# A change to a kernel

A Trainium2 kernel in raw Bass. Each change is traced through the code before it is run; then its result is given, and at the end why.

## The inputs

From the reference program:

~~~python
D_MODEL = 1024
BATCH = 1
SEQ = 512
DEPTH = 1
HEAD_DIM = 128
MIX_WIDTH = D_MODEL
GDN_WIDTH = MIX_WIDTH // 2
RET_WIDTH = MIX_WIDTH - GDN_WIDTH
GDN_HEADS = GDN_WIDTH // HEAD_DIM
RET_HEADS = RET_WIDTH // HEAD_DIM
SHORT_CONV = 4
FFN_CONV = 3
D_FF = ((8 * D_MODEL // 3 + 255) // 256) * 256
CHUNK = 64
RET_ROPE_BASE = 10000.0
EPS = 1e-6
IN_SPLITS = (GDN_WIDTH, GDN_WIDTH, GDN_WIDTH, GDN_WIDTH, GDN_HEADS, GDN_HEADS,
             RET_WIDTH, RET_WIDTH, RET_WIDTH, RET_WIDTH)
IN_COLS = 4 * GDN_WIDTH + 2 * GDN_HEADS + 4 * RET_WIDTH
DEPTH_2 = 2
HEAD_DIM_2 = 64
Q_HEADS = 8
KV_HEADS = 2
GROUP = Q_HEADS // KV_HEADS
ATTN_WIDTH = Q_HEADS * HEAD_DIM_2
KV_WIDTH = KV_HEADS * HEAD_DIM_2
WINDOW = 128
BLOCK = 128
POOL_WIDTH = D_MODEL - ATTN_WIDTH
POOL_WINDOWS = (2, 4, 8, 16)
POOL_GROUPS = len(POOL_WINDOWS)
POOL_GC = POOL_WIDTH // POOL_GROUPS
EVEN_IN = ATTN_WIDTH + 2 * KV_WIDTH + ATTN_WIDTH + POOL_WIDTH + POOL_WIDTH
CONV_WIDTH = D_MODEL
CONV_K = 31
def setup_inputs(seed=0):
    out = dict(first_inputs(seed))
    for name, value in second_inputs(seed + 1).items():
        if name != "x":
            out[name + "_2"] = value
    return out
def setup_inputs(seed=0):
    import zlib
    import numpy as np
    out = dict(_drawn_inputs(seed))
    spreads = {}
    factors = {'gdn_norm_w': 4.504, 'mlp_norm_w': 2.939, 'a_sinks_2': 3.802, 'c_ln_b_2': 4.766}
    for name, (base, spread) in spreads.items():
        noise = np.random.default_rng([zlib.crc32(name.encode()), seed]).standard_normal(out[name].shape)
        drawn = base * np.exp(spread * noise) if base else spread * noise
        out[name] = __import__('jax').numpy.asarray(drawn.astype(out[name].dtype))
    for name, factor in factors.items():
        out[name] = (out[name] * factor).astype(out[name].dtype)
    return out
~~~

## The kernel

This version passes the check below. Parts that the changes do not touch are left out, as marked.

~~~python
import math
from contextlib import ExitStack
import numpy as np
import concourse.bass as bass
from concourse import mybir
P = 128
S = 512
D = 1024
KT = D // P
NB = S // P
H = 4
GW = H * P
# ... lines 13 to 31 left out
MUL, ADD, SUB = ALU.mult, ALU.add, ALU.subtract
# ... lines 33 to 48 left out
              (1, 0, 0, 4), (1, 0, 4, 4), (1, 1, 0, 4), (1, 1, 4, 2), (1, 1, 6, 2),
              (2, 0, 0, 2), (2, 0, 2, 2), (2, 0, 4, 2), (2, 1, 0, 2), (2, 1, 2, 2), (2, 1, 4, 2))
FILL = {1: 0, 2: 1, 3: 2, 5: 3, 6: 4, 7: 5, 8: 6}
TAP_PHASES = 4
TAP_STEPS = 8
HEAD = TAP_PHASES * (TAP_STEPS - 1)
GPW = S + HEAD
CONV_AFTER = {2 * k + 4: k for k in range(KT)}
SHIFT_AFTER = 8
SQUARES_AT = {11: (0, 1), 13: (2, 3), 15: (4,), 17: (5,), 19: (6, 7)}
SUMS_AFTER = 20
REST_BANK = [4, 5, 4, 5, 6, 7, 4, 5]
RET_GAP = [21, 22, 23, 24]
DECAYED_AT = [20, 21, 23, 25]
ROTATED_AT = {16: (16,), 17: (17,), 18: (18,), 19: (19,), 21: (20,), 22: (21, 22), 23: (21, 23)}
BK = 8
LEVEL_AT = {21: 2, 22: 3, 23: 4, 24: 5}
FIRST_LEVEL = min(LEVEL_AT.values())
SILU_AT = {3: [0], 4: [1], 5: [2], 6: [3], 7: [4], 8: [5], 9: [6], 10: [7], 11: [8, 9], 12: [10, 11]}
T_AT = min(LEVEL_AT)
QUADS = (U1, U2, U6, U7)
WIDE = (12, U8, U8 + 4)
def unit_half(n):
    for q in QUADS:
        if 0 <= n - 2 * q < 8:
            return q + (n - 2 * q) % 4, (n - 2 * q) // 4
    return n // 2, n % 2
def halves_when_done(u):
    for q in QUADS:
        if 0 <= u - q < 4:
            return 2 * q + 5 + u - q
    for q in WIDE:
        if 0 <= u - q < 4:
            return 2 * q + 8
    return 2 * u + 2
def wide(u):
    return any(0 <= u - q < 4 for q in WIDE)
def split_when_free(p):
    if p == U5 // 2:
        return 2 * U5 - 7
    return 4 * p - 2 if 2 * (p - 2) in QUADS else 4 * (p - 1)
def m7(n):
    return M7 + n + (1 if n > SHIFT_AFTER else 0)
def squares_before(st):
    return 8 * (st if st < 3 else st - 1)
def group(p):
    return p if 2 * p < U5 else p - U5 // 2 + U4 // 2 + DOWN_GROUPS
def slot(p):
    return group(p) % 2
def loads_of_group(r):
    n = 0
    for q in range(r % 2, r + 1, 2):
        n += 0 if q < 2 else 1 if q == 2 else 3 if group(U6 // 2) <= q < group(U7 // 2) else 2
    return n
def loads_before(p):
    return loads_of_group(group(p))
def down_half(n):
    if not 2 * U4 <= n < 2 * U5:
        return None
    j, r = divmod(n - 2 * U4, DOWN_HALVES)
    if j == 0:
        return 0, FIRST_PAIR[r][0], r
    return j, min(r // 4, 2), r % 4 if r < 8 else r - 8
def build(nc, a, const, out):
    ctx = ExitStack()
    with ctx:
        base = (nc.sbuf_base + 31) // 32 * 32
        def at(name, shape, dt, off):
            return nc.alloc_sbuf_tensor_at(name, shape, dt, offset=base + off)
        def sem(name):
            return ctx.enter_context(nc.semaphore(name))
        RAW = at("raw", [P, 2, KT, 256], F32, 0)
        WH = at("w_hi", [P, 4, 4, P], F32R, 16384)
        WL = at("w_lo", [P, 4, 4, P], F32R, 24576)
        XA = at("x_a", [P, KT, 2, S], F32R, 32768)
        AR = 65536
# ... lines 125 to 130 stand in the diff
        VEC = PAR[:, 0:NVEC]
        GCW = PAR[:, 88:136].rearrange("p (i t) -> p i t", i=4)
        MCW = PAR[:, 136:268].rearrange("p (i t) -> p i t", i=3)
        DCW = PAR[:, 272:520].rearrange("p (i t) -> p i t", i=CK)
        RCOL = at("rstd_col", [P, NB], F32, G + 7200)
        CB = at("const_bias", [P, 4], F32, G + 7232)
        KQ = at("kq", [P, H, 2, S], F32, AR)
        V = at("v", [P, H, S], F32, AR + 16384)
        RV = at("ret_v", [P, H, NB, P], F32, AR + 24576)
        XT = at("x_t", [P, KT, S], F32, AR + 16384)
# ... lines 141 to 146 stand in the diff
        DIAG = at("k_gram_diagonal", [P, NB * H, P], F32, AR + 65536)
        QSQ = at("q_sq_and_o_sq", [P, H, S], F32, AR + 112640)
        EB = at("eb", [P, NB * H, P], F32, AR + 65536)
        XZ = at("xz", [P, NB, H, P], F32, AR + 73728)
        LB = at("lb", [P, NB * H, P], F32, AR + 73728)
        RR = at("rr", [P, H, S], F32, AR + 73728)
        VB = at("vb", [P, H, P], F32, AR + 81920)
        KD = at("kd", [P, H, P], F32, AR + 86016)
        UU = at("uu", [P, H, P], F32, AR + 90112)
        QD = at("qd", [P, H, P], F32, AR + 92160)
        ST8 = at("state", [P, H, P], F32, AR + 94208)
        CS = at("cos_sin", [P, 2, S], F32, AR + 96256)
        DR = at("ret_decay", [P, H, S], F32, AR + 100352)
        RQ = at("rq", [P, 2, S], F32, AR + 108544)
        RK = at("rk", [P, 2, S], F32, AR + 112640)
        RS = at("ret_s", [P, NB, P], F32, AR + 116736)
        RKT = at("ret_k_by_token", [P, 3, P], F32, AR + 118784)
        RST = at("ret_state", [P, 3, P], F32, AR + 120320)
        RQX = at("ret_q_decayed", [P, 2, 3, P], F32, AR + 121856)
        SC = at("scratch", [P, 4, S], F32, AR + 124960)
        MASK = at("masks", [P, 3 * P + 6 * 64], F32, AR + 133152)
        AB = at("ab", [16, S], F32, AR + 136224)
        ABR = at("ab_raw", [P, KT, 8], F32, AR + 138272)
        SM = at("small", [P, 12, 16], F32, G + 7264)
        ABW = at("ab_hi_lo", [P, KT, 16], F32R, AR + 116736)
        ABT = SM[:, 0:2, :].rearrange("p a b -> p (a b)").rearrange("p (c e) -> p c e", e=8)
        UPPER = MASK[:, 0:P]
        LOWER = MASK[:, P:2 * P]
        BLOCK = MASK[:, 2 * P:3 * P]
        EYEB = MASK[:, 3 * P:3 * P + BK]
        BLOCK32 = MASK[:, 3 * P + BK:3 * P + BK + 32]
        DQ = at("blocks_cut", [P, NB * H, 32], F32, AR + 73728)
        DH = at("blocks_half", [P, NB * H, 16], F32, AR + 73728 + 2048)
        DB = at("blocks", [P, NB * H, BK], F32, AR + 73728 + 3072)
        XD = at("blocks_inv", [P, NB * H, BK], F32, AR + 73728 + 4096)
# ... lines 182 to 187 stand in the diff
        KBETA = SM[:, 9, :]
        KSSQ = SM[:, 10, :]
        GC = SM[:, 4, :]
        EGC = SM[:, 5, :]
        BEN = SM[:, 6, :]
        KDC = SM[:, 7, :]
        SPR = SM[:, 8, :]
        SPM = SM[:, 9, :]
        SPB = SM[:, 10, :]
        ALD = SM[:, 11, 0:8]
        RES = at("res", [P, KT, S], F32, AR)
        XB = at("x_b", [P, KT, 2, S], F32R, AR + 16384)
        ACTS = at("mlp_act", [P, FT, 2, S], F32R, AR + 49152)
        XT2 = at("x_t2", [P, KT, S], F32, AR + 96256)
        SQ2 = at("sq2", [P, 2, S], F32, AR + 69632)
        XS2 = at("x_sums2", [P, 4, 2, 256], F32R, 32768 + 24576)
        XS3 = at("x_sums3", [P, 4, 2, 256], F32R, AR + 28672)
        XS4 = at("x_sums4", [P, 4, 2, 256], F32R, AR + 36864)
        XSUM = (ACTS[:, 0:4, :, 256:512], XS2[:, :, :, :], XS3[:, :, :, :], XS4[:, :, :, :])
        WSUM = at("w_sums", [P, 2, 4, P], F32, AR + 45056)
        XF = at("x_sums_f", [P, 5, 4, 256], F32, 32768)
        YSUM = at("y_sums", [P, 2, 256], F32, AR + 26624)
        CF = at("conv_f", [P, 4, S], F32, 32768 + 8256)
        PRODF = at("prod_f", [P, 2, S], F32, 32768 + 16448)
        SQ4B = at("sq4b", [P, 2, S], F32, AR + 16384)
        SQW = at("sq_weighted", [P, 2, S], F32, AR + 20480)
        ACCW = at("acc_weighted", [P, S], F32, AR + 24576)
        RFIN = at("rstd_final", [P, S], F32, AR + 26624)
        A3 = AR + 49152
        QS = at("q_s", [P, 4, S], F32, A3)
        KS = at("k_s", [P, S], F32, A3 + 8192)
        VS = at("v_s", [P, NB, P], F32, A3 + 10240)
        GA = at("ga", [P, 4, S], F32, A3 + 12288)
        GB = at("gb", [P, 4, S], F32, A3 + 20480)
        PL = at("pooled", [P, 4, S], F32, A3 + 28672)
        ALI = at("alibi", [P, QH, 256], F32, A3 + 36864)
        SB = at("scores", [P, 2, 4, 256], F32, A3 + 45056)
        PTS = at("probs_t", [P, 4, 2, P], F32, A3 + 53248)
        MIXF = at("mix_f", [P, 8, S], F32, A3 + 57344)
        PW = at("pool_w", [P, 4, P], F32, A3 + 73728)
        UPD = at("u_pad", [P, 3, S + 16], F32, A3 + 75776)
        ITAB = at("inv_cnt", [P, 4, 16], F32, A3 + 82112)
        AS = at("att_small", [P, 8, 8], F32, A3 + 82368)
        SINK = at("sink", [P, QH], F32, A3 + 82624)
        SQ3 = at("sq3", [P, 2, S], F32, A3 + 82656)
        Y = at("y", [P, KT, S], F32, A3 + 57344)
        GLU = at("glu", [P, 2, S], F32, A3)
        GH = at("glu_hi", [P, 2, GPW], F32R, A3 + 4096)
        GL = at("glu_lo", [P, 2, GPW], F32R, A3 + 8416)
        DCWH = at("tap_hi", [P, 32, KT], F32R, A3 + 12736)
        DCWL = at("tap_lo", [P, 32, KT], F32R, A3 + 13760)
        EYE32 = at("eye32", [P, 32], F32, A3 + 14784)
        CV = at("conv", [P, KT, S], F32, A3 + 17344)
        SQ5 = at("sq5", [P, KT, S], F32, AR + 16384 + 16384)
        TW0 = at("tap_w0", [P, 2, TAP_STEPS, P], F32R, A3 + 17344 + 8192)
        LSQ = at("ln_sq", [P, 2, S], F32, A3 + 33728)
        GT3 = at("gate3", [P, KT, S], F32, A3 + 57344)
        TW = at("tap_w", [P, 4, 2, TAP_STEPS, P], F32R, AR + 16384)
        ABUF = at("a_buf", [P, 4, S], F32, A3 + 41920)
        CT = at("c_t", [P, 2, S], F32, A3 + 50112)
        REST = at("x_by_token", [P, NB, D], F32, A3)
        YTOK = at("y_by_token", [P, NB, D], F32, A3 + 57344)
        WPOST = at("post_w", [P, D], F32, A3 + 75776)
        PS = ctx.enter_context(nc.psum_tensor("ps", [P, 8, S], F32))
        MX = PS[:, 4:8, :]
        MEAN = CT[:, 0, :]
        RPOST = PS[:, 6, :]
        YT = [PS[:, b, :] for b in (5, 7, 5, 7, 5, 7, 5, 4)]
        IN_PSUM = 5
        PRE1_STAT = PS[:, 6, :]
        DSUM = SQ3[:, 0, :]
        SSUM = SQ3[:, 1, :]
        LOGVAR = LSQ[:, 0, :]
        OFFSUM = PS[:, 7, :]
        RLN = PS[:, 6, :]
        raw_in = [sem("raw_in0"), sem("raw_in1")]
# ... lines 264 to 287 left out
        gu_ready, osq_added = sem("gu_ready"), sem("o_and_q_squares_added")
# ... lines 289 to 338 left out
        def f32(ap):
            return ap.bitcast(F32)
# ... lines 341 to 344 left out
        def _(sp):
# ... lines 346 to 381 left out
            sp.dma_start(ALD[:, 0:4], a["gdn_a_log"][0].rearrange("(a n) -> a n", a=1)
                         .broadcast_to([P, 4])).then_inc(c2_in, 16)
            sp.dma_start(ALD[:, 4:8], a["gdn_dt_bias"][0].rearrange("(a n) -> a n", a=1)
                         .broadcast_to([P, 4])).then_inc(c2_in, 16)
# ... lines 386 to 422 left out
            for p in range(U5 // 2, U6 // 2):
# ... lines 424 to 433 left out
                if j == 1:
# ... lines 435 to 439 left out
                    sp.dma_start(SINK[:, :], a["a_sinks_2"][0].rearrange("(a n) -> a n", a=1)
                                 .broadcast_to([P, QH])).then_inc(ali_in, 16)
# ... lines 442 to 451 left out
            for p in range(U7 // 2, U7 // 2 + 8):
# ... lines 453 to 458 left out
                if j == 2:
                    sp.wait_ge(op_src, 32)
                    sp.dma_start(WPOST[:, :], a["post_norm_2"][1:2, :].broadcast_to([P, D])) \
# ... lines 462 to 515 left out
        def _(gp):
            def split_lo(n, later=0):
                gp.wait_ge(w_hi, later + n + 1)
                nc.gpsimd.tensor_tensor(ring_half(WL, n), raw_half(n), f32(ring_half(WH, n)), SUB) \
# ... lines 520 to 523 left out
            nc.gpsimd.memset(ONES[:, :], 1.0).then_inc(ones_ready, 1)
# ... lines 525 to 527 left out
            for k in range(KT):
# ... lines 529 to 532 left out
                ins = nc.gpsimd.tensor_tensor(first_ring(WL, k), first_raw(k), f32(first_ring(WH, k)), SUB)
# ... lines 534 to 542 left out
            nc.gpsimd.tensor_tensor(LB[:, :, :], LOWER.unsqueeze(1).broadcast_to([P, 16, P]),
                                    KBETA.unsqueeze(2).broadcast_to([P, 16, P]), MUL).then_inc(lb_ready, 1)
# ... lines 545 to 547 left out
            def decayed_queries(h):
# ... lines 549 to 553 left out
                nc.gpsimd.tensor_tensor(RQX[:, h % 2, :, :], RQ[:, h % 2, P:S].rearrange("p (c i) -> p c i", c=3),
                                        DR[:, h, P:2 * P].unsqueeze(1).broadcast_to([P, 3, P]), MUL) \
# ... lines 556 to 564 left out
            def tap_parts_made():
# ... lines 566 to 576 left out
                nc.gpsimd.tensor_tensor(DCWL[:, 1:32, :], DCW[:, :, :], f32(DCWH[:, 1:32, :]), SUB) \
                    .then_inc(tap_parts, 1)
                gp.wait_ge(tap_parts, 9)
            def tap_weights(k, parts=(0, 1)):
# ... lines 581 to 587 left out
                for part in parts:
                    taps = (DCWH, DCWL)[part]
                    w = TW0[:, part, :, :] if k == 0 else TW[:, k % 4, part, :, :]
                    nc.gpsimd.tensor_tensor(w.rearrange("p j (q c) -> p (j q) c", c=32),
                                            EYE32[:, :].unsqueeze(1).broadcast_to([P, 32, 32]),
                                            f32(taps[:, :, k]).unsqueeze(2).broadcast_to([P, 32, 32]), MUL) \
# ... lines 594 to 614 left out
        def _(act):
# ... lines 616 to 620 left out
            def step(ins):
                steps[0] += 1
                ins.then_inc(achain, 1)
                act.wait_ge(achain, steps[0])
# ... lines 625 to 737 left out
            def copy_blocks():
# ... lines 739 to 743 left out
                nc.scalar.activation(XD[:, :, :], EYEB.unsqueeze(1).broadcast_to([P, 16, BK]), ACT.Copy) \
# ... lines 745 to 754 left out
            for u in range(U1, U2):
# ... lines 756 to 778 left out
                if u == 13:
# ... lines 780 to 791 left out
                    nc.scalar.activation(T[:, :, :], T[:, :, :], ACT.Exp).then_inc(dexp, 1)
# ... lines 793 to 1146 left out
        def _(dve):
# ... lines 1148 to 1150 left out
            def step(ins):
                steps[0] += 1
                ins.then_inc(dchain, 1)
                dve.wait_ge(dchain, steps[0] if late[0] is None else late[0] + steps[0])
            def tile_done(u):
                dve.wait_ge(half_done, halves_when_done(u))
            def operand_lo(f, src, dst_lo, dst_hi, scale=1.0):
                dve.wait_ge(op_hi, f + 1)
                v.scalar_tensor_tensor(out=dst_lo, in0=src, scalar=scale, in1=f32(dst_hi), op0=MUL, op1=SUB) \
# ... lines 1160 to 1169 left out
            def lastdim(ap):
                return ap.unsqueeze(2).broadcast_to([P, 16, P])
# ... lines 1172 to 1211 left out
            def level(l):
# ... lines 1213 to 1222 left out
                mask = MASK[0:i1, 3 * P + 64 * l:3 * P + 64 * (l + 1)].rearrange("p (b s) -> p b s", s=s) \
                    .unsqueeze(1).broadcast_to([i1, H, 64 // s, s])
# ... lines 1225 to 1227 left out
                for c in range(NB):
                    dve.wait_ge(txp_filled, n + c + 1)
                    u_ = half(TT[0:i1, 4 * c:4 * c + 4, :], 1)
                    v.tensor_tensor(u_, u_, part(4 + c, 256), SUB).then_inc(upd_done, 1)
            def level_by_halves(l):
                s = 2 << l
                n = 4 * (l - FIRST_LEVEL)
                mask = MASK[:, 3 * P + 64 * l:3 * P + 64 * l + 32].unsqueeze(1).broadcast_to([P, H, 32])
# ... lines 1236 to 1239 left out
                for c in range(NB):
                    dve.wait_ge(txp_filled, n + c + 1)
                    for r in (slice(0, 64), slice(64, P)):
                        u_ = TT[r, 4 * c:4 * c + 4, r].rearrange("p h (b two s) -> p h b two s", two=2, s=s) \
                            [:, :, :, 1, :]
                        ins = v.tensor_tensor(u_, u_, PS[r, 4 + c, 256:256 + P]
                                              .rearrange("p (h b s) -> p h b s", h=H, s=s), SUB)
                    ins.then_inc(upd_done, 1)
            def inverse_transposed():
                dve.wait_ge(t2_ready, 1)
                for c in range(NB):
                    v.transpose(TT[:, 4 * c:4 * c + 4, :], T[:, 4 * c:4 * c + 4, :]).then_inc(tt_ready, 1)
            def level_blocks(l):
                dve.wait_ge(upd_done, 4 * (l - FIRST_LEVEL))
                if l == 3:
                    for c in range(NB):
                        v.transpose(T[:, 4 * c:4 * c + 4, :], TT[:, 4 * c:4 * c + 4, :]).then_inc(t_taken, 1)
                if l == 4:
                    for r in (slice(0, 32), slice(64, 96)):
                        v.transpose(T[r, :, r], TT[r, :, r]).then_inc(t_taken, 1)
                if l == 5:
                    lo, hi = slice(0, 32), slice(32, 64)
                    v.transpose(T[hi, :, lo], TT[lo, :, hi]).then_inc(t_taken, 1)
                    v.transpose(T[hi, :, hi], TT[hi, :, hi]).then_inc(t_taken, 1)
            def by_block(ap):
                return ap.rearrange("p (b c) -> p b c", c=BK).unsqueeze(1).broadcast_to([P, 16, P // BK, BK])
            def cut_blocks():
                dve.wait_ge(blocks_cut, 4)
                step(v.tensor_tensor(DQ[:, :, :], DQ[:, :, :], BLOCK32.unsqueeze(1).broadcast_to([P, 16, 32]), MUL))
# ... lines 1269 to 1271 left out
                step(v.tensor_tensor(XD[:, :, 0:1], XD[:, :, 0:1], DB[:, :, 0:1], SUB))
            def eliminate(k):
                w = k + 1
                step(v.stream_shuffle(XS[:, :, :].rearrange("p a c -> p (a c)"),
                                      XD[:, :, :].rearrange("p a c -> p (a c)"),
                                      [i // BK * BK + k for i in range(32)]))
                step(v.tensor_tensor(XP[:, :, 0:w], XS[:, :, 0:w],
                                     DB[:, :, k:k + 1].broadcast_to([P, 16, w]), MUL))
                step(v.tensor_tensor(XD[:, :, 0:w], XD[:, :, 0:w], XP[:, :, 0:w], SUB))
            def ret_scores(h):
                if h == 0:
                    dve.wait_ge(dr_in, 16)
                dve.wait_ge(rs_filled, 4 * h + 4)
                v.tensor_tensor(RS[:, :, :], PS[:, 5, :].rearrange("p (c i) -> p c i", c=NB),
                                DR[:, h, 0:P].unsqueeze(1).broadcast_to([P, NB, P]), MUL).then_inc(rs_ready, 4)
                dve.wait_ge(rk_filled, RK_FILLED0 + 2 * h + 2)
                v.tensor_copy(RST[:, 0, :], PS[:, 7, 0:P]).then_inc(rs_ready, 1)
                for c in (1, 2):
                    dve.wait_ge(rs_ready, 7 * h + 4 + c)
                    v.scalar_tensor_tensor(out=RST[:, c, :], in0=RST[:, c - 1, :],
                                           scalar=float((1.0 - 2.0 ** (-5 - h)) ** P),
                                           in1=PS[:, 7, c * P:(c + 1) * P], op0=MUL, op1=ADD).then_inc(rs_ready, 1)
            def keys(c):
                kt = PS[:, 4, :].rearrange("p (h d) -> p h d", h=H)
                dve.wait_ge(tok_filled, 2 * c + 1)
                if c > 0:
                    state(c - 1)
                v.tensor_tensor(KD[:, :, :], kt, KDC[:, 4 * c:4 * c + 4].unsqueeze(2)
                                .broadcast_to([P, H, P]), MUL).then_inc(tokk_ready, 1)
                if c > 0:
                    v.tensor_tensor(QD[:, :, :], KQ[:, :, 1, c * P:(c + 1) * P],
                                    EB[:, 4 * c:4 * c + 4, :], MUL).then_inc(qd_ready, 1)
            def state(c):
                dve.wait_ge(so_filled, 2 * c + 2)
                for h in range(H):
                    ps = PS[:, 7, h * P:(h + 1) * P]
                    if c == 0:
                        ins = v.tensor_copy(ST8[:, h, :], ps)
                    else:
                        ins = v.scalar_tensor_tensor(out=ST8[:, h, :], in0=ST8[:, h, :],
                                                     scalar=EB[:, 4 * c + h, P - 1:P], in1=ps,
                                                     op0=MUL, op1=ADD)
                ins.then_inc(s_ready, 1)
            def corrected(c):
                dve.wait_ge(tokv_ready, 4 * (c + 1))
                dve.wait_ge(ks_filled, c)
                for h in range(H):
                    ins = v.scalar_tensor_tensor(out=VB[:, h, :], in0=PS[:, 6, h * P:(h + 1) * P],
                                                 scalar=BEN[:, 4 * c + h:4 * c + h + 1], in1=VB[:, h, :],
                                                 op0=MUL, op1=ADD)
                ins.then_inc(vb_corrected, 1)
            def add_output_squares(c, n):
                dve.wait_ge(rsq_ready, 3 if c == 0 else 4)
                q = QSQ[:, :, c * P:(c + n) * P]
                v.tensor_tensor(q, q, RR[:, :, c * P:(c + n) * P], ADD).then_inc(osq_added, 1)
            for u in range(U1, U2):
                if u == 4:
                    dve.wait_ge(ab_filled, 1)
                    v.tensor_tensor(AB[:, :], PS[0:16, 7, :], RSTD[0:16, :], MUL).then_inc(ab_rows, 1)
                if u == 8:
                    dve.wait_ge(abt_filled, 1)
                    dve.wait_ge(c2_in, 64)
                    abt = PS[:, 7, 0:64].rearrange("p (c two e) -> p c two e", two=2, e=8)
                    step(v.tensor_copy(ABT, abt[:, :, 0, :]))
                    step(v.tensor_tensor(ABT, ABT, abt[:, :, 1, :], ADD))
                    v.tensor_copy(RCOL[:, :], PS[:, 6, 0:NB]).then_inc(rcol_ready, 1)
                    spm, spr, spb = (x.rearrange("p (c h) -> p c h", h=H) for x in (SPM, SPR, SPB))
                    step(v.tensor_tensor(spr, ABT[:, :, 0:4],
                                         ALD[:, 4:8].unsqueeze(1).broadcast_to([P, NB, H]), ADD))
                    step(v.scalar_tensor_tensor(out=SPM, in0=SPR, scalar=-1.0, in1=SPR, op0=MUL, op1=ALU.min))
                    step(v.tensor_scalar(SPR, SPR, 0.0, None, ALU.max))
                    v.tensor_copy(spb, ABT[:, :, 4:8]).then_inc(sp_in, 1)
                if u == 12:
                    dve.wait_ge(sp_done, 1)
                    gg = GG.rearrange("p (c h) -> p c h", h=H)
                    spr = SPR.rearrange("p (c h) -> p c h", h=H)
                    step(v.tensor_tensor(SPR, SPR, SPM, ADD))
                    step(v.scalar_tensor_tensor(out=gg, in0=spr, scalar=-1.0,
                                                in1=ALD[:, 0:4].unsqueeze(1).broadcast_to([P, NB, H]),
# ... lines 1351 to 1358 stand in the diff
                    v.tensor_reduce(KSSQ, DIAG[:, :, :], AX.X, ADD).then_inc(kssq_ready, 1)
                if u == 13:
                    dve.wait_ge(gc_filled, 1)
                    v.tensor_copy(GC, PS[:, 4, 0:16]).then_inc(gc_ready, 1)
                    v.tensor_tensor(CS[:, 0, :], CS[:, 0, :], RSTD[:, :], MUL)
                    step(v.tensor_tensor(CS[:, 1, :], CS[:, 1, :], RSTD[:, :], MUL))
                    dve.wait_ge(rk_ready, 1)
                    step(v.tensor_tensor(VBETA, BETA, RKN, MUL))
                    v.tensor_tensor(KBETA, VBETA, RKN, MUL).then_inc(gb_ready, 1)
                    dve.wait_ge(gb_ready, 1)
                    dve.wait_ge(eb_ready, 1)
                    step(v.scalar_tensor_tensor(out=BEN, in0=KBETA, scalar=-1.0, in1=EGC, op0=MUL, op1=MUL))
                    dve.wait_ge(eb_ready, 2)
                    v.tensor_tensor(TT[:, :, :], MX16, lastdim(GC), SUB).then_inc(x1_ready, 1)
                    dve.wait_ge(x1_ready, 1)
                    v.tensor_scalar(T[:, :, :], TT[:, :, :], 0.0, None, ALU.min).then_inc(dmm_ready, 1)
                    v.tensor_scalar(M[:, :, :], TT[:, :, :], 0.0, None, ALU.max).then_inc(dmm_ready, 1)
                if u == 14:
                    dve.wait_ge(dexp, 1)
                    v.tensor_tensor(T[:, :, :], T[:, :, :], UPPER.unsqueeze(1).broadcast_to([P, 16, P]), MUL) \
                        .then_inc(dt_ready, 1)
                    dve.wait_ge(lb_ready, 1)
                    dve.wait_ge(dexp, 2)
                    step(v.tensor_tensor(M[:, :, :], M[:, :, :], LB[:, :, :], MUL))
                    v.tensor_tensor(M[:, :, :], GRAM[:, :, :], M[:, :, :], MUL).then_inc(m_ready, 1)
                if u == 16:
                    dve.wait_ge(m_ready, 1)
                    dve.wait_ge(dt_ready, 1)
                    v.tensor_copy(KDC.unsqueeze(2), T[:, :, P - 1:P])
                    dve.wait_ge(qk_filled, 1)
                    v.tensor_tensor(QKT[:, :, :], MX16, T[:, :, :], MUL).then_inc(qkt_ready, 1)
                    cut_blocks()
                    tile_done(16)
                    rotate_first(16)
                    for k in range(1, BK - 1):
                        eliminate(k)
                    dve.wait_ge(qkt_ready, 1)
                    v.tensor_tensor(T[:, :, :].rearrange("p a (b c) -> p a b c", c=BK),
                                    XD[:, :, :].unsqueeze(2).broadcast_to([P, 16, P // BK, BK]),
                                    by_block(BLOCK), MUL).then_inc(t2_ready, 1)
                if u in LEVEL_AT:
                    level(LEVEL_AT[u])
                if u in RET_GAP:
                    ret_scores(RET_GAP.index(u))
                if u + 1 in LEVEL_AT and u in LEVEL_AT:
                    level_blocks(LEVEL_AT[u + 1])
                if u in (24, 26, 28, 30):
                    keys((u - 24) // 2)
                if u == 31:
                    corrected(3)
                    add_output_squares(0, 3)
                    for h in range(H):
                        operand_lo(8 + h, RV[:, h, :, :].rearrange("p b i -> p (b i)"), XA[:, h, 1, :],
                                   XA[:, h, 0, :])
                if not 12 <= u < 16 and not 17 <= u < 24:
                    tile_done(u)
                if u == 0:
                    dve.wait_ge(rstd_ready, 1)
                if u < 12:
                    conv_tile(u)
                elif u < 16:
                    pass
                elif u < 24:
                    if u == 19:
                        inverse_transposed()
                    for n in ROTATED_AT.get(u, ()):
                        tile_done(n)
                        if n > 16 and (n, u) != (21, 23):
                            rotate_first(n)
                        if (n, u) != (21, 22):
                            rotate_second(n)
                else:
                    v.tensor_tensor(GT[:, u - 24, :], PS[:, u % 4, :], RSTD[:, :], MUL).then_inc(bank_free, 1)
                if u == 1:
                    dve.wait_ge(ab_in, 16)
                    v.tensor_copy(ABW[:, :, 0:8], ABR[:, :, :]).then_inc(ab_split, 1)
                    dve.wait_ge(ab_split, 1)
                    v.tensor_tensor(ABW[:, :, 8:16], ABR[:, :, :], f32(ABW[:, :, 0:8]), SUB).then_inc(ab_split, 1)
# ... lines 1437 to 1476 left out
            with dve.Fori(0, 11) as i:
# ... lines 1478 to 1497 left out
                for j in range(2):
# ... lines 1499 to 1501 left out
                    v.tensor_tensor(act_lo, PRODF[:, j, :], f32(act_hi), SUB).then_inc(ff_lo, 1)
# ... lines 1503 to 1508 left out
            def x_sum_lo(i):
                dve.wait_ge(xsum_hi, i + 1)
                v.tensor_tensor(XSUM[i][:, :, 1, :], XF[:, (1, 4, 2, 0)[i], :, :], f32(XSUM[i][:, :, 0, :]), SUB) \
                    .then_inc(xsum_lo, 1)
            def w_sums(j):
# ... lines 1514 to 1519 left out
                v.tensor_tensor(WSUM[:, 1, :, :], WSUM[:, 0, :, :], w11, SUB).then_inc(wsum_ready, 1)
                v.tensor_tensor(w21, w11, w21, SUB).then_inc(wsum_ready, 1)
            def last_w_sum(j):
# ... lines 1523 to 1525 left out
                v.tensor_tensor(WSUM[:, 0, :, :], RAW[:, g % 2, 4:8, 0:P], WSUM[:, 1, :, :], SUB) \
# ... lines 1527 to 1548 left out
            step(v.tensor_tensor(XF[:, 2, :, :], XF[:, 3, :, :], XF[:, 1, :, :], SUB))
            v.tensor_tensor(XF[:, 1, :, :], XF[:, 1, :, :], XF[:, 0, :, :], SUB).then_inc(xsum_f, 1)
            dve.wait_ge(xsum_f, 1)
            v.tensor_tensor(XF[:, 4, :, :], XF[:, 3, :, :], XF[:, 1, :, :], SUB).then_inc(xsum_f, 1)
# ... lines 1553 to 1556 left out
            v.tensor_tensor(XF[:, 0, :, :], XF[:, 0, :, :], XF[:, 4, :, :], SUB).then_inc(xsum_f, 1)
# ... lines 1558 to 1584 left out
            def scores(j):
# ... lines 1586 to 1595 left out
                step(v.tensor_tensor(AS[:, 3, 0:4], sink, AS[:, 0, 0:4], SUB))
                v.tensor_scalar(AS[:, 1, 0:4], AS[:, 0, 0:4], -1.0, None, MUL).then_inc(sc_ready, 1)
            def normalize(j):
# ... lines 1599 to 1603 left out
                v.tensor_tensor(sb, sb, AS[:, 4, 0:4].unsqueeze(2).broadcast_to([P, 4, 256 - lo]), MUL) \
                    .then_inc(p_ready, 1)
            def pool(g):
# ... lines 1607 to 1612 left out
                step(v.scalar_tensor_tensor(out=PL[:, g, :], in0=src[:, 16:], scalar=0.5 ** (g + 1),
                                            in1=UPD[:, 0, 16:], op0=MUL, op1=SUB))
                step(v.tensor_tensor(src[:, 16:32], src[:, 16:32], ITAB[:, g, :], MUL))
                v.tensor_tensor(PL[:, g, 0:16], src[:, 16:32], UPD[:, 0, 16:32], SUB).then_inc(pool_ready, 1)
# ... lines 1617 to 1692 left out
            def glu(k):
# ... lines 1694 to 1705 left out
                v.tensor_tensor(GL[:, k % 2, HEAD:], GLU[:, k % 2, :], f32(GH[:, k % 2, HEAD:]), SUB) \
# ... lines 1707 to 1723 left out
            def center(k):
                dve.wait_ge(dchain, steps[0])
                dve.wait_ge(cv_ready, k + 1)
                v.scalar_tensor_tensor(out=CV[:, k, :], in0=CV[:, k, :], scalar=vec("dw_b", k), in1=MEAN,
                                       op0=ADD, op1=SUB).then_inc(centered, 1)
# ... lines 1729 to 1740 left out
            def ln_statistics():
                dve.wait_ge(lnsum_filled, 2)
                dve.wait_ge(mean_squared, 1)
                step(v.scalar_tensor_tensor(out=ACC[:, :], in0=PS[:, 6, :], scalar=1.0 / D, in1=ACC[:, :],
                                            op0=MUL, op1=SUB))
# ... lines 1746 to 1838 left out
        def _(pe):
# ... lines 1840 to 1859 left out
            def deltanet_ssq():
# ... lines 1861 to 1864 left out
                for h in range(H):
                    mm(PS[:, 4 + h, :], ONES[:, :], QSQ[:, h, :], start=True, stop=True).then_inc(rssq_filled, 1)
# ... lines 1867 to 2025 left out
            def stat(st):
                pe.wait_ge(acc_done, squares_before(st) + 8)
                mm(PS[:, 7, :], ONES[:, :], ACC[:, :], start=True, stop=True).then_inc(stat_filled, 1)
            def attention_stat():
                pe.wait_ge(acc_done, squares_before(4) + 7)
                mm(PS[:, 7, :], ONES[:, :], ACC[:, :], start=True, stop=False)
                pe.wait_ge(sq_ready, squares_before(5))
                mm(PS[:, 7, :], ONES[:, :], SQ3[:, 1, :], start=False, stop=True).then_inc(stat_filled, 1)
            def pre1_stat():
                pe.wait_ge(acc5_ready, KT - 2)
                mm(PRE1_STAT, ONES[:, :], ACC[:, :], start=True, stop=True).then_inc(stat_filled, 1)
            def final_stats():
                stat(2)
                pe.wait_ge(accw_done, KT)
                mm(PS[:, 6, :], ONES[:, :], ACCW[:, :], start=True, stop=True).then_inc(stat_filled, 1)
            def rstd_columns(n):
                pe.wait_ge(rstd_ready, n)
                for b in range(NB):
                    ins = mm(PS[:, 6, b:b + 1], RSTD[0:1, b * P:(b + 1) * P], ONES[0:1, 0:1],
# ... lines 2045 to 2047 left out
            for _ in range(11):
                mm(PS[:, 7, 0:P], ONES[:, :], ONES[:, :], start=True, stop=True)
# ... lines 2050 to 2083 left out
            def level(l):
# ... lines 2085 to 2109 left out
                for c in range(NB):
                    pe.wait_ge(xs_ready, n + c + 1)
                    for h in range(H):
                        a_ = 4 * c + h
                        if l == 5:
                            ins = mm(PS[0:64, 4 + c, 256 + h * 64:256 + (h + 1) * 64], T[0:64, a_, 0:64],
                                     half(XZ[0:64, c, h, :], 1), start=True, stop=True)
                        else:
                            for r in halves:
                                ins = mm(PS[r, 4 + c, 256 + h * 32:256 + (h + 1) * 32], T[r, a_, r],
# ... lines 2120 to 2132 left out
                pe.wait_ge(o_ready, c)
                for h in range(H):
                    ins = mm(PS[:, 6, h * P:(h + 1) * P], KQ[:, h, 0, c * P:(c + 1) * P], ST8[:, h, :],
                             start=True, stop=True)
                ins.then_inc(ks_filled, 1)
            def new_values(c):
                pe.wait_ge(tokv_ready, 4 * (c + 1))
                if c >= 1:
                    pe.wait_ge(vb_corrected, c)
                    pe.wait_ge(s_ready, c)
                for h in range(H):
                    ins = mm(PS[:, 7, h * P:(h + 1) * P], TT[:, 4 * c + h, :], VB[:, h, :], start=True, stop=True)
                ins.then_inc(u_filled, 1)
            def out_and_state(c):
                pe.wait_ge(u_ready, c + 1)
                if c >= 1:
                    pe.wait_ge(qd_ready, c)
                    pe.wait_ge(vb_corrected, c)
                else:
                    pe.wait_ge(ro_ready, 4)
                for h in range(H):
                    o = PS[:, 6, h * P:(h + 1) * P]
                    ins = mm(o, UU[:, h, :], QKT[:, 4 * c + h, :], start=True, stop=(c == 0))
                    if c >= 1:
                        ins = mm(o, ST8[:, h, :], QD[:, h, :], start=False, stop=True)
                ins.then_inc(so_filled, 1)
                if c < NB - 1:
                    if c == 0:
                        pe.wait_ge(tokk_ready, 1)
                    for h in range(H):
                        ins = mm(PS[:, 7, h * P:(h + 1) * P], KD[:, h, :], UU[:, h, :], start=True, stop=True)
                    ins.then_inc(so_filled, 1)
            def ret_ssq(r):
                pe.wait_ge(rsq_ready, 1)
                pe.wait_ge(tokk_ready, r + 1)
                pe.wait_ge(tokv_ready, 4 * (r + 1))
                for h in range(2):
                    ins = mm(PS[:, 4 + h, :], ONES[:, :], RR[:, 2 * r + h, :], start=True, stop=True)
                ins.then_inc(rssq_filled, 1)
            for u in range(U1, U2):
                if 12 <= u < 15:
                    wide_half(2 * u, XA)
                    wide_half(2 * u + 1, XA)
                elif u == 15:
                    ret_value_blocks()
                elif u == 26:
                    unit(u, u, XA, between=lambda: new_values(0))
                elif u == 31:
                    unit(u, u, XA, between=lambda: key_state(3), third=lambda: new_values(3))
                else:
                    unit(u, u, XA)
                if u == 5:
                    pe.wait_ge(ab_split, 2)
                    pe.wait_ge(rstd_ready, 1)
                    for k in range(KT):
                        if k > 0:
                            mm(PS[0:8, 7, :], ABW[:, k, 0:8], XA[:, k, 1, :], start=False, stop=False)
                        ins = mm(PS[0:16, 7, :], ABW[:, k, :], XA[:, k, 0, :], start=k == 0, stop=k == KT - 1)
                        if k == 0:
                            mm(PS[0:8, 7, :], ABW[:, k, 0:8], XA[:, k, 1, :], start=False, stop=False)
                    ins.then_inc(ab_filled, 1)
                if u == 7:
                    pe.wait_ge(ab_rows, 1)
                    pe.wait_ge(ident_in, 16)
                    rstd_columns(1)
                    for c in range(NB):
                        ins = tr(PS[:, 7, 16 * c:16 * c + 16], AB[:, c * P:(c + 1) * P], IDENT[0:16, 0:16])
                    ins.then_inc(abt_filled, 1)
                if u == 12:
                    pe.wait_ge(conv_ready, 12)
                    pe.wait_ge(silu_done, 4)
                    pe.wait_ge(rcol_ready, 1)
                    for c in range(NB):
                        for h in range(H):
                            ins = mm(PS[:, 4 + c, h * P:(h + 1) * P], KQ[:, h, 0, c * P:(c + 1) * P],
                                     KQ[:, h, 0, c * P:(c + 1) * P], start=True, stop=True)
# ... lines 2209 to 2221 stand in the diff
                    pe.wait_ge(eb_ready, 2)
                    pe.wait_ge(silu_done, 8)
                    for c in range(NB):
                        for h in range(H):
                            ins = mm(PS[:, 4 + c, h * P:(h + 1) * P], KQ[:, h, 0, c * P:(c + 1) * P],
                                     KQ[:, h, 1, c * P:(c + 1) * P], start=True, stop=True)
                    ins.then_inc(qk_filled, 1)
                if u in LEVEL_AT:
                    heads = sum(g < u for g in RET_GAP)
                    if heads:
                        pe.wait_ge(ro_ready, heads)
                        pe.wait_ge(rs_ready, 7 * heads)
                    level(LEVEL_AT[u])
                if u in RET_GAP:
                    pe.wait_ge(qkt_ready, 1)
                    ret_head(RET_GAP.index(u))
                if u == 24:
                    pe.wait_ge(rs_ready, 28)
                    pe.wait_ge(upd_done, 16)
                    by_token(0)
                if u == 25:
                    ret_ssq(0)
                if u == 26:
                    pe.wait_ge(rr_ready, 1)
                    by_token(1)
                    out_and_state(0)
                if u == 27:
                    key_state(1)
                    ret_ssq(1)
                if u == 28:
                    new_values(1)
                    pe.wait_ge(rr_ready, 2)
                    by_token(2)
                    out_and_state(1)
                if u == 29:
                    key_state(2)
                if u == 30:
                    new_values(2)
                    by_token(3)
                    out_and_state(2)
                if u == 31:
                    out_and_state(3)
            for k in range(KT):
                unit(U2 + k, M2 + k, XA, fill=1 if k == 0 else None)
            unit(U3, M3, XB, fill=2)
            pe.wait_ge(rr_ready, 2 + H)
            stat(1)
            for j in range(1, 4):
                unit(U3 + j, M3 + j, XB)
            with pe.Fori(0, 10) as i:
                for j in range(4):
                    unit(U3 + 4 + j, M3 + 4 + j, XB, later=i * 8, mlater=i * 4)
            pe.wait_ge(ff_hi, 16)
            pe.wait_ge(ff_lo, 16)
            def part_product(n, out, x, first, last=True):
                for s_ in (w_hi, w_lo):
                    pe.wait_ge(s_, n + 1)
                for k in range(4):
                    ins = three(out, WH[:, n % 4, k, :], WL[:, n % 4, k, :], x[:, k, 0, :], x[:, k, 1, :],
                                first and k == 0, last and k == 3)
                return ins
            def seven_products(j):
                n = 2 * U4 + DOWN_HALVES * j + 8
                x11, x21, x22 = (ACTS[:, k0:k0 + 4, :, t0:t0 + 256] for k0, t0 in ((0, 0), (4, 0), (4, 256)))
                c1, c2 = (PS[:, (M4 + 2 * j + t) % 4, :] for t in range(2))
                pe.wait_ge(xsum_lo, 4)
                pe.wait_ge(bank_free, M4 + 2 * j)
                for i, (b, x) in enumerate(((4, x11), (5, XSUM[1]), (6, XSUM[0]), (7, XSUM[2]))):
                    ins = part_product(n + i, PS[:, b, 0:256], x, True)
                    ins.then_inc(half_done, 1)
                part_product(n + 4, c1[:, 0:256], x21, False, False).then_inc(half_done, 1)
                part_product(n + 5, c1[:, 256:512], x22, False).then_inc(half_done, 1)
                part_product(n + 6, c2[:, 0:256], XSUM[3], False).then_inc(half_done, 1)
            for i, (g, t, k0, kn) in enumerate(FIRST_PAIR):
                if g == 0 and k0 == 0:
                    pe.wait_ge(bank_free, M4 + t - 3)
# ... lines 2298 to 2377 left out
            for _ in range(17):
                mm(PS[:, 4, 0:P], ONES[:, :], ONES[:, :], start=True, stop=True)
# ... lines 2380 to 2397 left out
            def shift_mean():
                pe.wait_ge(bank_free, M7 + SHIFT_AFTER + 1 - 3)
                pe.wait_ge(shift_sum, 1)
                mm(PS[:, (M7 + SHIFT_AFTER + 1) % 4, :], ONES[:, :], ACC[:, :], start=True, stop=True) \
                    .then_inc(shift_filled, 1)
            def ln_sums():
                pe.wait_ge(cv_ready, KT)
                pe.wait_ge(dsum_ready, 1)
                mm(PS[:, 7, :], ONES[:, :], DSUM, start=True, stop=True).then_inc(lnsum_filled, 1)
                pe.wait_ge(lsq_added, KT - 1)
                mm(PS[:, 6, :], ONES[:, :], SSUM, start=True, stop=True).then_inc(lnsum_filled, 1)
# ... lines 2409 to 2435 left out
def constants():
# ... lines 2437 to 2461 left out
    return {
# ... lines 2463 to 2467 left out
        "inv_cnt": np.broadcast_to((1.0 / cnt).astype(f)[None], (P, 4, 16)).copy(),
# ... lines 2469 to 2471 left out
def by_partition(x):
    return x.reshape(-1, P).T
def laid_out(inputs):
    x = {name: np.ascontiguousarray(inputs[name]) for name in _AS_GIVEN}
    x["a_sinks_2"] = np.ascontiguousarray(x["a_sinks_2"][:, SCORE_ORDER])
    x["x"] = np.ascontiguousarray(inputs["x"][0].T.reshape(KT, P, S).transpose(1, 0, 2))
# ... lines 2478 to 2505 left out
~~~

## The check

Each version is built for the chip and then run in the instruction-level simulator with its race detector on. The run must end, and the outputs must be finite and agree with the reference within bounds. A version can fail by a data race, a semaphore race, a deadlock, NaN or inf, wrong values, a read of memory that it has not written, or a refusal by the build. The simulator fills memory that was never written with NaN and refuses most reads of bytes that still belong to an earlier tile.

## Change 1, to the kernel above

~~~diff
--- before.py
+++ after.py
@@ -125,6 +125,7 @@
         G = 204800
         IDENT = at("ident", [P, P], F32, G)
         ONES = at("ones", [P, P], F32, G + 512)
+        ONESR = at("ones_r", [P, P], F32R, G + 512)
         RSTD = at("rstd", [P, S], F32, G + 1024)
         ACC = at("acc", [P, S], F32, G + 3072)
         PAR = at("params", [P, NPAR], F32, G + 5120)
@@ -141,6 +142,8 @@
         GT = at("gates", [P, 8, S], F32, AR + 32768)
         M = at("m", [P, NB * H, P], F32, AR + 32768)
         T = at("t", [P, NB * H, P], F32, AR + 40960)
+        GUH = at("decay_steps_hi", [P, NB * H, P], F32R, AR + 40960)
+        GUL = at("decay_steps_lo", [P, NB * H, P], F32R, AR + 32768)
         TT = at("tt", [P, NB * H, P], F32, AR + 49152)
         QKT = at("qkt", [P, NB * H, P], F32, AR + 57344)
         GRAM = at("k_gram", [P, NB * H, P], F32, AR + 57344)
@@ -182,6 +185,9 @@
         XS = at("row_spread", [P, NB * H, BK], F32, AR + 73728 + 5120)
         XP = at("row_product", [P, NB * H, BK], F32, AR + 73728 + 6144)
         GG = SM[:, 2, :]
+        SMR = at("small_r", [P, 12, 16], F32R, G + 7264)
+        GGH = SMR[:, 5, :]
+        GGL = SMR[:, 4, :]
         BETA = SM[:, 3, :]
         RKN = SM[:, 0, :]
         VBETA = SM[:, 1, :]
@@ -1351,8 +1357,12 @@
                                                 op0=MUL, op1=MUL))
                     step(v.tensor_scalar(SPB, SPB, 1.0, None, ADD))
                     step(v.reciprocal(BETA, SPB))
-                    v.tensor_tensor(T[:, :, :], UPPER.unsqueeze(1).broadcast_to([P, 16, P]), lastdim(GG), MUL) \
-                        .then_inc(gu_ready, 1)
+                    step(v.tensor_copy(GGH, GG))
+                    step(v.tensor_tensor(GGL, GG, f32(GGH), SUB))
+                    v.tensor_tensor(GUH[:, :, :], UPPER.unsqueeze(1).broadcast_to([P, 16, P]), lastdim(f32(GGH)),
+                                    MUL).then_inc(gu_ready, 1)
+                    v.tensor_tensor(GUL[:, :, :], UPPER.unsqueeze(1).broadcast_to([P, 16, P]), lastdim(f32(GGL)),
+                                    MUL).then_inc(gu_ready, 1)
                     dve.wait_ge(g_copied, 1)
                     step(v.tensor_tensor(DIAG[:, :, :], GRAM[:, :, :],
                                          IDENT[:, :].unsqueeze(1).broadcast_to([P, 16, P]), MUL))
@@ -2209,13 +2219,15 @@
                     ins.then_inc(g_filled, 1)
                 if u == 13:
                     pe.wait_ge(g_copied, 1)
-                    pe.wait_ge(gu_ready, 1)
+                    pe.wait_ge(gu_ready, 2)
                     mm(PS[:, 4, 0:16], UPPER, GG, start=True, stop=True).then_inc(gc_filled, 1)
                     for c in (1, 2, 3, 0):
                         if c == 0:
                             pe.wait_ge(gc_ready, 1)
-                        ins = mm(PS[:, 4 + c, :], ONES[:, :],
-                                 T[:, 4 * c:4 * c + 4, :].rearrange("p h i -> p (h i)"), start=True, stop=True)
+                        mm(PS[:, 4 + c, :], ONESR[:, :],
+                           GUH[:, 4 * c:4 * c + 4, :].rearrange("p h i -> p (h i)"), start=True, stop=False)
+                        ins = mm(PS[:, 4 + c, :], ONESR[:, :],
+                                 GUL[:, 4 * c:4 * c + 4, :].rearrange("p h i -> p (h i)"), start=False, stop=True)
                     ins.then_inc(gcb_filled, 1)
                 if u == 14:
                     pe.wait_ge(x1_ready, 1)
~~~

### Trace

1. Hunks in order.
 - Hunk 1: `ONESR`, F32R `[P, P]` at `G + 512`, the bytes of `ONES`.
 - Hunk 2: `GUH`, F32R, 16·128·4 = 8192 bytes at AR+40960 (bytes of `T`). `GUL`, the same size at AR+32768 (bytes of `M`).
 - Hunk 3: `SMR`, a second allocation in F32R over the bytes of `SM`. `GGH` is row 5 (row of `EGC`), `GGL` is row 4 (row of `GC`).
 - Hunk 4 (DVE, u = 12): one multiply into `T` becomes two chained steps and two multiplies, with `gu_ready` incremented twice.
 - Hunk 5 (PE, u = 13): wait of 2 on `gu_ready`; one F32 matmul per bank 4..7 becomes two F32R matmuls, start then stop.

2. `ONESR`: who writes those bytes? `nc.gpsimd.memset(ONES[:, :], 1.0).then_inc(ones_ready, 1)` fills the same 512 bytes per partition with 1.0. PE reads `ONES` long before u = 13: 11 warm-up matmuls, then the statistics. PE's own wait on `ones_ready` is in left-out lines, but the new read follows those older reads on the same queue. No listed name other than `ONES` overlaps G+512..G+1024: `IDENT` ends at G+512 and `RSTD` begins at G+1024. 1.0 has a mantissa of zero, so reading it as F32R changes no value. Nothing writes under the name `ONESR`; in terms of bytes it is written. Whether a build check follows F32R producers by name is not shown, and the Trainium skill does not say. This stays as residual doubt, not a finding.

3. `GUL`: does an earlier tenant still live at AR+32768..40960 when u = 12 writes it? Listed names there are `M`, `GT`, `XB`, `XS4` and `RES`-phase buffers. `RV` ends at AR+32768 exactly (24576 + 4·4·128·4 = 32768). `XT` ends at 16384 + 16384 = 32768. `V` ends at 24576. `RES` ends at 16384. `XA` in absolute terms ends at 65536, which is AR+0. `GT` is first written in the branch u ≥ 24, `XB` and `XS4` in the MLP phase. `M` itself is first written at u = 13 by the DVE. So nothing owns those bytes before u = 12, and the write takes no WAR hazard.

4. `GUH` sits where the old product sat, written at the same point of the same queue. Its earlier owners are therefore the listed ones for AR+40960..49152: `T`, second half of `GT`, `XB`, part of `XS4`, `WSUM`, all later.

5. Rows 4 and 5 of `SM` before u = 12: `ABT` takes rows 0 and 1, `GG` 2, `BETA` 3, `SPR` 8, `SPM` 9, `SPB` 10, `ALD` 11. Rows 4 and 5 have only `GC` and `EGC`. Neither is made before `gc_filled`, which PE signals at u = 13. The rows are free.

6. DVE chain at u = 12. `GG` is written by a `step`, which waits `dchain` for its own increment. Then come `SPB` and `BETA`. `step(v.tensor_copy(GGH, GG))` waits for completion; `step(v.tensor_tensor(GGL, GG, f32(GGH), SUB))` reads complete data and waits too. The two wide multiplies read `GGH`, `GGL` and `UPPER` after that. The Trainium skill says that a same-engine read-after-write needs a semaphore; each dependent pair here has one. The wide multiplies write disjoint bytes and neither reads the other's output.
 The step count rises by two. `steps[0]` is a Python counter and waits use `steps[0]` or `late[0] + steps[0]`, so the later counts follow it. No printed line on another engine names `dchain`.

7. Does the `GC` write at u = 13 race the read of `GGL`? `v.tensor_copy(GC, PS[:, 4, 0:16])` follows `dve.wait_ge(gc_filled, 1)`. PE signals `gc_filled` after `pe.wait_ge(gu_ready, 2)`, and the second increment rides on the multiply that reads `GGL`. The read is ordered before the write. `EGC` replaces `GGH`: its exponent needs `GC`, which exists only after that same chain. The activation lines are left out, but a writer of exp(`GC`) that did not wait for `GC` would have had no data. That also closes the row 5 overlap.

8. `gu_ready`: 0 at start; 1 after `GUH`, 2 after `GUL`. DVE is strict FIFO and both increments are its own, so reaching 2 means both. The only printed wait is PE's, now at 2, and the maximum is 2, so no deadlock and no ambiguity. With the old threshold of 1 `GUL` could be unfinished; the hunk moves it.

9. Is there a cycle? DVE at u = 12 issues both multiplies before `dve.wait_ge(g_copied, 1)`, and PE's wait at u = 13 needs `g_copied` and `gu_ready`. Neither multiply depends on PE's u = 13 work. PE's `c == 0` wait on `gc_ready` needs DVE's copy, which needs only `gc_filled`, issued earlier on PE. DVE reaches u = 13 with its remaining u = 12 work independent of that block. No cycle.

10. PSUM groups. First trip, c = 1: bank 5 gets `GUH[:, 4:8, :]` with `start=True`, 512 columns, then `GUL[:, 4:8, :]` with `start=False`. c = 2 and 3 do the same in banks 6 and 7. Last, c = 0: bank 4, after `gc_ready`, so DVE's read of `PS[:, 4, 0:16]` is complete. Each bank has one open group, started and finished back to back, covering all 128 partitions and 512 fp32, one 2 KiB bank. The start clears its own bank only. `g_copied` holds PE until the Gram banks are emptied, as before.

11. Reuse of `GUH` and `GUL` after PE reads them. At u = 13 DVE writes `T` and `M` after `x1_ready`, itself after `dve.wait_ge(eb_ready, 2)` and a read of `MX16`. `gcb_filled` is on `ins`, the `GUL` matmul of c = 0, the last of eight. The skill states that matmuls start and complete in program order, so that signal covers all reads. The waiter on `gcb_filled` is in left-out lines. The subtraction over `MX16` is right only if it waits for bank 4, whose final write is now that last `GUL` matmul; the increment moved with it. `M` is newly involved, but its write comes after the same DVE wait as `T`.

12. Operand legality. Both matmul operands are F32R, as in `mm(PS[0:16, 7, :], ABW[:, k, :], XA[:, k, 0, :], ...)`, where 512 moving columns are also used. F32R outputs from DVE with an F32 operand and a bitcast F32 operand match the `ABW` split. `f32` calls `bitcast`, and `lastdim` then broadcasts `[P, 16]` to `[P, 16, P]`. The inputs start at partition 0. Offsets are multiples of 4.

13. Values. `GGH` is `GG` rounded to F32R; `GGL` is the residual, rounded. Multiplying by `UPPER` (0 or 1) is exact, and the ones are exact, so the fp32 sum loses only the residual's rounding. `GC` still comes from `UPPER, GG` in F32; the difference `MX16 - GC` shifts by far less than any loose bound, and positive exponents are clipped by `min`/`max` with 0. No NaN arises, because `UPPER` and `GG` are finite.

14. Weighing. No fault follows from the printed lines. The riskiest new access is `GUL` on the bytes of `M`: its early write is closed by the list of tenants in step 3, its late overwrite by `eb_ready` of 2 behind `gcb_filled` on the last `GUL` matmul. Residual doubts are the producer-less F32R name `ONESR` and left-out waits. The forecast is that the version passes.

Verdict before the run: it passes the check (chance of passing: 87 in 100).

### Result

The version read memory that it had not written, or went out of bounds.

~~~text
RuntimeError: Attempt to read data for sbuf tensor ones_r_55 (id: 12) accessed memory that's potentially conflicting with
  - ones_54 (line 117, 
~~~

## Trying a fix

The message says that a read through `ones_r` touched bytes that conflict with `ones`; it is cut after "line 117,", which counts to the shared allocation line in `at`, not to the faulting read. `ONES` and `ONESR` both sit at `G + 512`, and only the `memset` of `ONES` writes there. The u = 13 matmuls then read through `ONESR`, a tensor never written, so step 2's "in terms of bytes it is written" fails. The `ONESR` allocation line set it off. `GGH`, `GGL`, `GUH` and `GUL` are written under their own tensors before their reads. `ONESR` needs bytes of its own and an F32R write. Filling it in place would merely turn the conflict on later reads of `ONES`. The bytes of `TT` have no listed earlier owner before u = 13.

~~~diff
--- before.py
+++ after.py
@@ -126,5 +126,5 @@
         IDENT = at("ident", [P, P], F32, G)
         ONES = at("ones", [P, P], F32, G + 512)
-        ONESR = at("ones_r", [P, P], F32R, G + 512)
+        ONESR = at("ones_r", [P, P], F32R, AR + 49152)
         RSTD = at("rstd", [P, S], F32, G + 1024)
         ACC = at("acc", [P, S], F32, G + 3072)
@@ -1358,4 +1358,5 @@
                     step(v.tensor_scalar(SPB, SPB, 1.0, None, ADD))
                     step(v.reciprocal(BETA, SPB))
+                    step(v.tensor_copy(ONESR[:, :], ONES[:, :]))
                     step(v.tensor_copy(GGH, GG))
                     step(v.tensor_tensor(GGL, GG, f32(GGH), SUB))
~~~

The chained copy writes `ONESR` under its own name before both `gu_ready` increments, so PE's wait of 2 covers it. `TT` overwrites those bytes only after `eb_ready` reaches 2, which likely lies behind `gcb_filled`, as for `T` and `M`. DVE's read of `ONES` is likely ordered through earlier statistics. The chain count grows by one and follows `steps[0]`. A second fault could still hide in the rows that `SMR` and `SM` share or in the new F32R groups; passing remains likely. Chance of passing: 83 in 100.

The patched version passed the check.

The run confirms that a separate `ONESR`, written as F32R before its reads, passes the check; the patched version was not run on a chip. The patch removes the ownership conflict and keeps the hi/lo matmuls. By the code the matmuls read the same ones either way, so it only quiets the check. It gives up 512 bytes per partition of `TT`'s area until u = 13 and adds one chained DVE step. That `TT` waits for the last `ONESR` read rests on left-out lines, a guess that the forecast marks as likely; so does the order of the DVE's read of `ONES` after its `memset`. Step 2's words "in terms of bytes it is written" are true of the bytes; what fails is taking that as enough for the check.

## Why change 1 failed

The rule comes from the check's text and the message: the simulator refuses most reads of bytes that still belong to another allocated tensor, even where the values there are right. Before the change, the matmul read `ONES` under the name that the `memset` had filled, and `T` under the name that the DVE had written.

By the code, a chip would read the same 1.0 patterns at the same address, so the overlay itself is an objection of the checker (not run on a chip).

The trace in hindsight. Step 2 went wrong. It saw the fault, "Nothing writes under the name `ONESR`; in terms of bytes it is written", and filed it as "residual doubt". It assumed that byte coverage satisfies the check, and asked only whether a build check follows F32R producers. The check's own sentence about bytes "that still belong to an earlier tile" speaks to this case. The printed code shows the contrast: `GUH` is a second allocation but is written as `GUH` first, while elsewhere one F32R allocation is read as F32 through `f32(ap)`, which returns `ap.bitcast(F32)`. `ONESR` has neither; the patched version gives it the first.

Step 3 names some tenants only as "`RES`-phase buffers", and step 4's list leaves out `TW` and `SQ5`. `XS3` covers AR+28672 to AR+36864, `TW` AR+16384 to AR+49152, and `SQ5` AR+32768 to AR+49152. By their names, and by the printed uses of `XS3` and `TW`, these are later-phase buffers, so the conclusion stands. Step 14 carries the slip of step 2 forward: "No fault follows from the printed lines" is false, and the riskiest new access was the read of `ONESR`, not `GUL` on the bytes of `M`.

To carry over. When a change adds a second allocation over live bytes, in another dtype or the same, check that something writes them under that new allocation before its first read, and that nothing then reads them under the old one without a new write; a buffer of its own, written in the new dtype, or a bitcast view of one allocation avoids the ownership conflict in this simulator.
